# TensorE warm-up at kernel start, reworked filler matmuls in the final norm, and finer output parts

A Trainium2 kernel in raw Bass, reviewed for correctness before it was run.

## The reference

~~~python
import jax, jax.numpy as jnp
from jax import lax
import numpy as np
D_MODEL = 2048
BATCH = 1
SEQ = 256
DEPTH = 1
DEC_BATCH = 1
DEC_SEQ = 64
PAST_LEN = 128
CHUNK = 64
WINDOW = 128
WIN_CHUNKS = WINDOW // CHUNK
HEAD_DIM = 64
ATTN_WIDTH = D_MODEL // 2
N_Q_HEADS = ATTN_WIDTH // HEAD_DIM
N_KV_HEADS = N_Q_HEADS // 4
GQA_GROUP = N_Q_HEADS // N_KV_HEADS
KV_WIDTH = N_KV_HEADS * HEAD_DIM
POOL_WINDOWS = (2, 4, 8, 16)
N_POOL_GROUPS = len(POOL_WINDOWS)
POOL_WIDTH = D_MODEL - ATTN_WIDTH
POOL_GROUP_WIDTH = POOL_WIDTH // N_POOL_GROUPS
POOL_HIST = max(POOL_WINDOWS) - 1
D_FF = 4 * D_MODEL
PLE_DIM = 256
IN_WIDTH = ATTN_WIDTH + 2 * KV_WIDTH + POOL_WIDTH + 2 * D_MODEL
NORM_EPS = 1e-6
MASK_VALUE = -1e30
kernel_name = "chunk_causal_swa_sink_pool_hybrid_step"
def rmsnorm(x, g):
    xf = x.astype(jnp.float32)
    xf = xf * lax.rsqrt(jnp.mean(xf * xf, axis=-1, keepdims=True) + NORM_EPS)
    return (xf * g.astype(jnp.float32)).astype(x.dtype)
def alibi_slopes():
    h = np.arange(1, N_Q_HEADS + 1, dtype=np.float32)
    slopes = np.power(np.float32(2.0), -8.0 * h / N_Q_HEADS).astype(np.float32)
    return jnp.asarray(slopes).reshape(N_KV_HEADS, GQA_GROUP)
def block_attn(q, k, v, q_pos, k_pos, sinks):
    s = jnp.einsum('bnqkgd,bnskd->bnkgqs', q, k).astype(jnp.float32) * (HEAD_DIM ** -0.5)
    dist = jnp.abs(q_pos[:, :, None] - k_pos[:, None, :]).astype(jnp.float32)
    s = s - alibi_slopes()[None, None, :, :, None, None] * dist[None, :, None, None]
    qc = q_pos // CHUNK
    kc = k_pos // CHUNK
    valid = ((k_pos[:, None, :] >= 0)
             & (kc[:, None, :] <= qc[:, :, None])
             & (kc[:, None, :] > qc[:, :, None] - WIN_CHUNKS))
    s = jnp.where(valid[None, :, None, None], s, MASK_VALUE)
    sink = jnp.broadcast_to(sinks.astype(jnp.float32).reshape(N_KV_HEADS, GQA_GROUP)[None, None, :, :, None, None],
                            s.shape[:-1] + (1,))
    probs = jax.nn.softmax(jnp.concatenate([s, sink], axis=-1), axis=-1)[..., :-1]
    return jnp.einsum('bnkgqs,bnskd->bnqkgd', probs.astype(v.dtype), v)
def window_attention(q, k, v, hist_k, hist_v, sinks):
    bsz, L = q.shape[0], q.shape[1]
    if hist_k is None:
        nc = L // CHUNK
        qb = q.reshape(bsz, nc, CHUNK, N_KV_HEADS, GQA_GROUP, HEAD_DIM)
        kc = k.reshape(bsz, nc, CHUNK, N_KV_HEADS, HEAD_DIM)
        vc = v.reshape(bsz, nc, CHUNK, N_KV_HEADS, HEAD_DIM)
        pad = jnp.zeros_like(kc[:, :1])
        kb = jnp.concatenate([jnp.concatenate([pad, kc[:, :-1]], axis=1), kc], axis=2)
        vb = jnp.concatenate([jnp.concatenate([pad, vc[:, :-1]], axis=1), vc], axis=2)
        q_pos = jnp.arange(L, dtype=jnp.int32).reshape(nc, CHUNK)
        k_pos = jnp.concatenate([q_pos - CHUNK, q_pos], axis=1)
        new_k, new_v = k[:, -WINDOW:], v[:, -WINDOW:]
    else:
        qb = q.reshape(bsz, 1, L, N_KV_HEADS, GQA_GROUP, HEAD_DIM)
        k_all = jnp.concatenate([hist_k, k], axis=1)
        v_all = jnp.concatenate([hist_v, v], axis=1)
        kb, vb = k_all[:, None], v_all[:, None]
        q_pos = (PAST_LEN + jnp.arange(L, dtype=jnp.int32))[None]
        k_pos = jnp.concatenate([PAST_LEN - WINDOW + jnp.arange(WINDOW, dtype=jnp.int32),
                                 q_pos[0]])[None]
        new_k, new_v = k_all[:, -WINDOW:], v_all[:, -WINDOW:]
    out = block_attn(qb, kb, vb, q_pos, k_pos, sinks)
    return out.reshape(bsz, L, ATTN_WIDTH), new_k, new_v
def pool_mix(u, hist, pos0):
    L = u.shape[1]
    xp = jnp.concatenate([hist, u], axis=1).astype(jnp.float32)
    cs = jnp.concatenate([jnp.zeros_like(xp[:, :1]), jnp.cumsum(xp, axis=1)], axis=1)
    pos = pos0 + jnp.arange(L, dtype=jnp.int32)
    parts = []
    for g, w in enumerate(POOL_WINDOWS):
        sl = slice(g * POOL_GROUP_WIDTH, (g + 1) * POOL_GROUP_WIDTH)
        total = cs[:, POOL_HIST + 1:, sl] - cs[:, POOL_HIST + 1 - w:POOL_HIST + 1 - w + L, sl]
        cnt = jnp.minimum(w, pos + 1).astype(jnp.float32)
        parts.append(total / cnt[None, :, None])
    mean = jnp.concatenate(parts, axis=-1)
    return (mean - u.astype(jnp.float32)).astype(u.dtype)
def trunk_layer(h, p, hist_k, hist_v, hist_u, pos0, lw):
    bsz, L, _ = h.shape
    n1 = rmsnorm(h, lw['g_mix'])
    z = n1 @ lw['w_in']
    o = np.cumsum([0, ATTN_WIDTH, KV_WIDTH, KV_WIDTH, POOL_WIDTH, D_MODEL, D_MODEL])
    q = z[..., o[0]:o[1]].reshape(bsz, L, N_Q_HEADS, HEAD_DIM)
    k = z[..., o[1]:o[2]].reshape(bsz, L, N_KV_HEADS, HEAD_DIM)
    v = z[..., o[2]:o[3]].reshape(bsz, L, N_KV_HEADS, HEAD_DIM)
    u = z[..., o[3]:o[4]]
    g_a = z[..., o[4]:o[5]]
    g_b = z[..., o[5]:o[6]]
    a, new_k, new_v = window_attention(q, k, v, hist_k, hist_v, lw['sinks'])
    a = a @ lw['w_branch_a']
    if hist_u is None:
        hist_u = jnp.zeros((bsz, POOL_HIST, POOL_WIDTH), u.dtype)
        new_u = u[:, -POOL_HIST:]
    else:
        new_u = jnp.concatenate([hist_u, u], axis=1)[:, -POOL_HIST:]
    d = pool_mix(u, hist_u, pos0).reshape(bsz, L, N_POOL_GROUPS, POOL_GROUP_WIDTH)
    d = jnp.einsum('blgc,gce->blge', d, lw['pool_group_w']).reshape(bsz, L, POOL_WIDTH)
    b = (d * lw['pool_scale']) @ lw['w_branch_b']
    m = jax.nn.sigmoid(g_a) * a + jax.nn.sigmoid(g_b) * b
    h = h + m @ lw['w_out']
    hid = rmsnorm(h, lw['g_mlp']) @ lw['w_up']
    h = h + jnp.square(jax.nn.relu(hid)) @ lw['w_down']
    gate = jax.nn.sigmoid(rmsnorm(h, lw['g_ple']) @ lw['w_ple_gate'])
    e = rmsnorm((p @ lw['w_ple_proj']).astype(h.dtype), lw['g_ple_post'])
    h = h + gate * e
    return h, new_k, new_v, new_u
def setup_inputs(seed: int = 0) -> dict:
    key = jax.random.key(seed)
    ks = jax.random.split(key, 24)
    nrm = lambda k, shape, s=1.0: (jax.random.normal(k, shape, jnp.float32) * s)
    gain = lambda k, shape: 1.0 + 0.1 * jax.random.normal(k, shape, jnp.float32)
    return {
        'x_prompt': nrm(ks[0], (BATCH, SEQ, D_MODEL)),
        'x_sample': nrm(ks[1], (DEC_BATCH, DEC_SEQ, D_MODEL)),
        'cache_k': nrm(ks[2], (DEPTH, DEC_BATCH, WINDOW, N_KV_HEADS, HEAD_DIM)),
        'cache_v': nrm(ks[3], (DEPTH, DEC_BATCH, WINDOW, N_KV_HEADS, HEAD_DIM)),
        'state_pool': nrm(ks[4], (DEPTH, DEC_BATCH, POOL_HIST, POOL_WIDTH)),
        'p_prompt': nrm(ks[5], (DEPTH, BATCH, SEQ, PLE_DIM)),
        'p_sample': nrm(ks[6], (DEPTH, DEC_BATCH, DEC_SEQ, PLE_DIM)),
        'g_mix': gain(ks[7], (DEPTH, D_MODEL)),
        'w_in': nrm(ks[8], (DEPTH, D_MODEL, IN_WIDTH), D_MODEL ** -0.5),
        'attn_sinks': nrm(ks[9], (DEPTH, N_Q_HEADS), 0.5),
        'w_branch_a': nrm(ks[10], (DEPTH, ATTN_WIDTH, D_MODEL), ATTN_WIDTH ** -0.5),
        'pool_group_w': nrm(ks[11], (DEPTH, N_POOL_GROUPS, POOL_GROUP_WIDTH, POOL_GROUP_WIDTH), POOL_GROUP_WIDTH ** -0.5),
        'pool_scale': gain(ks[12], (DEPTH, POOL_WIDTH)),
        'w_branch_b': nrm(ks[13], (DEPTH, POOL_WIDTH, D_MODEL), POOL_WIDTH ** -0.5),
        'w_out': nrm(ks[14], (DEPTH, D_MODEL, D_MODEL), D_MODEL ** -0.5),
        'g_mlp': gain(ks[15], (DEPTH, D_MODEL)),
        'w_up': nrm(ks[16], (DEPTH, D_MODEL, D_FF), D_MODEL ** -0.5),
        'w_down': nrm(ks[17], (DEPTH, D_FF, D_MODEL), D_FF ** -0.5),
        'g_ple': gain(ks[18], (DEPTH, D_MODEL)),
        'w_ple_gate': nrm(ks[19], (DEPTH, D_MODEL, D_MODEL), D_MODEL ** -0.5),
        'w_ple_proj': nrm(ks[20], (DEPTH, PLE_DIM, D_MODEL), PLE_DIM ** -0.5),
        'g_ple_post': gain(ks[21], (DEPTH, D_MODEL)),
        'g_final': gain(ks[22], (D_MODEL,)),
    }
def reference(x_prompt, x_sample, cache_k, cache_v, state_pool, p_prompt, p_sample,
              g_mix, w_in, attn_sinks, w_branch_a, pool_group_w, pool_scale, w_branch_b,
              w_out, g_mlp, w_up, w_down, g_ple, w_ple_gate, w_ple_proj, g_ple_post, g_final):
    hp, hs = x_prompt, x_sample
    kp_l, vp_l, up_l, ksl, vsl, usl = [], [], [], [], [], []
    for i in range(DEPTH):
        lw = {'g_mix': g_mix[i], 'w_in': w_in[i], 'sinks': attn_sinks[i],
              'w_branch_a': w_branch_a[i], 'pool_group_w': pool_group_w[i],
              'pool_scale': pool_scale[i], 'w_branch_b': w_branch_b[i], 'w_out': w_out[i],
              'g_mlp': g_mlp[i], 'w_up': w_up[i], 'w_down': w_down[i], 'g_ple': g_ple[i],
              'w_ple_gate': w_ple_gate[i], 'w_ple_proj': w_ple_proj[i], 'g_ple_post': g_ple_post[i]}
        hp, kp, vp, up = trunk_layer(hp, p_prompt[i], None, None, None, 0, lw)
        hs, kk, vv, uu = trunk_layer(hs, p_sample[i], cache_k[i], cache_v[i], state_pool[i], PAST_LEN, lw)
        kp_l.append(kp); vp_l.append(vp); up_l.append(up)
        ksl.append(kk); vsl.append(vv); usl.append(uu)
    y_prompt = rmsnorm(hp, g_final)
    y_sample = rmsnorm(hs, g_final)
    new_k_prompt = jnp.stack(kp_l, 0)
    new_v_prompt = jnp.stack(vp_l, 0)
    new_pool_prompt = jnp.stack(up_l, 0)
    new_k_sample = jnp.stack(ksl, 0)
    new_v_sample = jnp.stack(vsl, 0)
    new_pool_sample = jnp.stack(usl, 0)
    return (y_prompt, y_sample, new_k_prompt, new_v_prompt, new_pool_prompt,
            new_k_sample, new_v_sample, new_pool_sample)
_drawn_inputs = setup_inputs
def setup_inputs(seed=0):
    import zlib
    import numpy as np
    out = dict(_drawn_inputs(seed))
    spreads = {}
    factors = {'attn_sinks': 8.0, 'g_ple': 4.642}
    for name, (base, spread) in spreads.items():
        noise = np.random.default_rng([zlib.crc32(name.encode()), seed]).standard_normal(out[name].shape)
        drawn = base * np.exp(spread * noise) if base else spread * noise
        out[name] = __import__('jax').numpy.asarray(drawn.astype(out[name].dtype))
    for name, factor in factors.items():
        out[name] = (out[name] * factor).astype(out[name].dtype)
    return out
~~~

## The kernel before

This version passed the check below.

Parts that the change does not touch are left out, as marked.

~~~python
from contextlib import ExitStack, contextmanager
import concourse.bass as bass
from concourse import mybir
ALU = mybir.AluOpType
ACT = mybir.ActivationFunctionType
AX = mybir.AxisListType
F32 = mybir.dt.float32
F32R = mybir.dt.float32r
P = 128
D = 2048
SEQ, DEC = 256, 64
T = DEC + SEQ
CHUNK = 64
HD = 64
NH, NKV = 16, 4
FF = 4 * D
PLE = 256
POOL_W = (16, 8, 4, 2)
HIST = max(POOL_W) - 1
EPS = 1e-6
MASK = -1e30
KD = D // P
KA = KD // 2
KP = PLE // P
NPAIR = NKV * HD // P
QPP = KA // NPAIR
FB = 4
KF = FF // P // FB
TILES = 16
UNIT = TILES * P
HALF = UNIT // 2
RAW = 4
SPLIT = 4
BANKS = 4
AHEAD = 2
SPLIT_AFTER = (6, 12)
U_KV = 0
U_Q = U_KV + 2 * NPAIR
U_U = U_Q + KA
U_POOL = U_U + KA
U_MIX = U_POOL + 1
MIX = 6
U_OUT = U_MIX + KA * MIX
U_P0 = U_OUT + KD
U_MLP = U_P0 + 1
U_P1 = U_MLP + (FB - 1) * 2 * KF
U_LAST = U_P1 + 1
U_GATE = U_LAST + 2 * KF
UNITS = U_GATE + KD
C_U = U_U
C_POOL = U_POOL
C_MIX = C_POOL + KA
C_OUT = C_MIX + KA * 8
C_P0 = C_OUT + KD
C_MLP = C_P0 + KD // 2
C_P1 = C_MLP + (FB - 1) * 2 * KF
C_LAST = C_P1 + KD // 2
C_GATE = C_LAST + 2 * KF
assert RAW == 4 and not any(c % BANKS for c in (C_U, C_POOL, C_MIX, C_OUT, C_P0, C_MLP, C_P1, C_LAST, C_GATE))
KX = 3 * CHUNK + SEQ
NB = T // CHUNK
KEYS = 2 * CHUNK
def window(b):
    return 0 if b == 0 else CHUNK * (b + 1)
PL = 2 * HIST + T
PL_S, PL_P = HIST, 2 * HIST + DEC
GROUPS = [(b, p) for p in range(NPAIR) for b in range(NB)]
NG = len(GROUPS)
STEPS = NG + 3
U_STEP = U_Q + QPP
assert U_STEP + STEPS - 1 == U_POOL
DOUBLINGS = [POOL_W[c * P * len(POOL_W) // (KA * P)].bit_length() - 1 for c in range(KA)]
DOUBLED = [sum(DOUBLINGS[:c + 1]) for c in range(KA)]
@contextmanager
def fours(eng, first, end):
    with eng.Fori(0, (end - first) // 4, 1) as k:
        yield k * 4 + first
LAST_BLOCKS = (0, P, T - P)
LAST_NEW = (0, P, 2 * P)
NL = len(LAST_BLOCKS)
Y_PARTS = ((0, 1), (1, 3), (3, 6), (6, 11), (11, KD))
BUSY = (4 * P, 4 * P, 4 * P, 2 * P, 2 * P, 2 * P, T // 2, T // 2, T, T, T, T)
def small_ready(eng, used, full, u, n, o):
    if o % 4 == 3:
        eng.wait_ge(used, 2 * u + o // 4 + 1)
    else:
        eng.wait_ge(full, 6 * n + 3 * (o // 4) + o % 4 + 1)
def encoder_step(nc, x, cache_k, cache_v, hist, p_in, weights, gains, post_scale, sinks, alibi,
                 inv_count, ident_in, y, kv_prompt, kv_sample, pool_out):
    ctx = ExitStack()
    with ctx:
        def sb(name, cols, dt=F32, on=ctx):
            return on.enter_context(nc.sbuf_tensor(name, [P, cols], dt))
        def psum(name):
            return ctx.enter_context(nc.psum_tensor(name, [P, 512], F32))
        def sem(name):
            return ctx.enter_context(nc.semaphore(name))
        raw = sb("raw", RAW * UNIT)
        w_hi = sb("w_hi", SPLIT * HALF, F32R)
        w_lo = sb("w_lo", SPLIT * HALF, F32R)
        xa_hi, xa_lo = sb("xa_hi", KD * T, F32R), sb("xa_lo", KD * T, F32R)
        h = sb("h", KD * T)
        kx = h[:, KA * T:KA * T + NPAIR * KX]
        vx = h[:, KA * T + NPAIR * KX:KA * T + 2 * NPAIR * KX]
        with ExitStack() as early:
            d_hi, d_lo = sb("d_hi", KA * T, F32R, early), sb("d_lo", KA * T, F32R, early)
            vt = sb("vt", NB * NPAIR * P, F32, early)
            bias = sb("bias", KA * KEYS, F32, early)
            prob = sb("prob", 3 * QPP * KEYS, F32, early)
            prob_t = sb("prob_t", 2 * QPP * P, F32, early)
            odd_sum = prob_t[:, 0:T]
            mx, neg, rs, es, rec = (sb(n, NG * QPP, F32, early) for n in ("mx", "neg", "rs", "es", "rec"))
        xb_hi, xb_lo = sb("xb_hi", KD * T, F32R), sb("xb_lo", KD * T, F32R)
        with ExitStack() as early:
            a_hi, a_lo = sb("a_hi", KA * T, F32R, early), sb("a_lo", KA * T, F32R, early)
            with ExitStack() as earlier:
                q = sb("q", 2 * KA * T, F32, earlier)
            b_hi, b_lo = sb("b_hi", KA * T, F32R, early), sb("b_lo", KA * T, F32R, early)
        e = sb("e", KD * T)
        p_raw = sb("p_raw", KP * T)
        p_hi, p_lo = sb("p_hi", KP * T, F32R), sb("p_lo", KP * T, F32R)
        e_sq = sb("e_sq", T)
# ... lines 123 to 132 left out
        ple = sb("ple", T)
        re = sb("re", T)
        tv = sb("tv", 2 * T)
        sq = sb("sq", 2 * T)
        sumsq, esum = sb("sumsq", T), sb("esum", T)
        r = sb("r", T)
        ones, ident = sb("ones", P), sb("ident", P)
        g_all = sb("g_all", 5 * KD)
        G_MIX, G_MLP, G_PLE, G_POST, G_FIN = range(5)
        pscale = sb("pscale", KA)
        sink = sb("sink", KA)
        def gain(g, c):
            return g_all[:, bass.ds(g * KD + c, 1)]
        def tt(c):
            return bass.ds(c * T, T)
        def duo(t, parity):
            return t[:, parity * T:(parity + 1) * T]
        def x_square(c):
            return duo(tv if c & 2 else sq, c % 2)
        acc = [psum(f"acc{i}") for i in range(BANKS)]
        s_ps, t_ps, o_ps, m_ps = psum("s_ps"), psum("t_ps"), psum("o_ps"), psum("m_ps")
        sums = (m_ps, s_ps)
        raw_in = [sem(f"raw_in{i}") for i in range(RAW)]
        hi_done = sem("hi_done")
        lo_done = sem("lo_done")
        used = sem("used")
        full = sem("full")
        taken = sem("taken")
        first_in = [sem(f"first_in{u}") for u in range(AHEAD)]
        x_in = [sem(f"x_in{i}") for i in range(4)]
        gains_in, const_in = sem("gains_in"), sem("const_in")
        kv_cache = sem("kv_cache")
        h_in = sem("h_in")
        p_loaded = sem("p_loaded")
        out_small = sem("out_small")
        y_out = sem("y_out")
        fill = sem("fill")
        xh, xl = sem("xh"), sem("xl")
        xs = sem("xs")
        xadd, xodd = sem("xadd"), sem("xodd")
        n_mm = sem("n_mm")
        n_var = sem("n_var")
        n_first = sem("n_first")
        n_std = sem("n_std")
        n_r = sem("n_r")
        v_tr, v_copy = sem("v_tr"), sem("v_copy")
        q_zero = sem("q_zero")
        line_a = sem("line_a")
        line_s = sem("line_s")
        dbl = sem("dbl")
        p_d = sem("p_d")
        ph, pl = sem("ph"), sem("pl")
        bh = sem("bh")
        at_qk = sem("at_qk")
        at_s = sem("at_s")
        at_c = sem("at_c")
        at_m = sem("at_m")
        at_e = sem("at_e")
        at_r = sem("at_r")
        at_p = sem("at_p")
        at_t, at_tc = sem("at_t"), sem("at_tc")
        at_o = sem("at_o")
        at_h, at_l = sem("at_h"), sem("at_l")
        ms = sem("ms")
        mv = sem("mv")
        ml = sem("ml")
        fh, fl = sem("fh"), sem("fl")
        fs, fa = sem("fs"), sem("fa")
        hc = sem("hc")
        zero = sem("zero")
        eh, el = sem("eh"), sem("el")
        e_s, e_add = sem("e_s"), sem("e_add")
        uh, ul = sem("uh"), sem("ul")
        gs = sem("gs")
        gv = sem("gv")
        spread = sem("spread")
        yv = sem("yv")
        CONSTS = 16 * 6
        block = ctx.enter_context(nc.Block())
        @block.sync
        def _(sp):
# ... lines 214 to 216 left out
            def load_half(u, half, done):
                cols = half * HALF
                nc.sync.dma_start(raw[:, u * UNIT + cols:u * UNIT + cols + HALF],
                                  weights[u * P:(u + 1) * P, cols:cols + HALF]).then_inc(done, 16)
            def load_x(i):
                part = slice(i * 4 * T, (i + 1) * 4 * T)
                nc.sync.dma_start(h[:, part], x[:, part]).then_inc(x_in[i], 16)
            nc.sync.dma_start(g_all[:, :], gains).then_inc(gains_in, 16)
# ... lines 225 to 245 left out
        def _(pool):
# ... lines 247 to 279 left out
            for c in range(KD):
# ... lines 281 to 285 left out
                nc.gpsimd.tensor_tensor(esum[:, :], esum[:, :], e_sq[:, :], ALU.add).then_inc(e_add, 1)
        @block.tensor
        def _(pe):
            def unit(u, parity, chunk, bank, depth, x_hi, x_lo, moving=None, ready=None, inner=False):
                for t in range(TILES):
# ... lines 291 to 296 left out
                    if ready:
                        ready(o, k)
                    at = (2 * parity + half) * HALF + (t % 8) * P
                    out = acc[(bank + o) % BANKS][:, 0:T]
                    m = moving(o, k) if moving else k
                    nc.tensor.matmul(out, w_hi[:, at:at + P], x_hi[:, m * T:(m + 1) * T], start=k == 0, stop=False)
                    nc.tensor.matmul(out, w_hi[:, at:at + P], x_lo[:, m * T:(m + 1) * T], start=False, stop=False)
                    mm = nc.tensor.matmul(out, w_lo[:, at:at + P], x_hi[:, m * T:(m + 1) * T],
                                          start=False, stop=k == depth - 1)
                    if t % 8 == 7:
# ... lines 307 to 309 left out
            def partition_sum(n, *sources):
                if n >= 2:
                    pe.wait_ge(n_var, n - 1)
                for i, src in enumerate(sources):
                    mm = nc.tensor.matmul(sums[n % 2][:, 0:T], ones[:, :], src,
                                          start=i == 0, stop=i == len(sources) - 1)
                mm.then_inc(n_mm, 1)
            def step(i):
                if 0 <= i - 3 < NG:
                    g = i - 3
                    b, p = GROUPS[g]
                    pe.wait_ge(at_tc, g + 1)
                    if g:
                        pe.wait_ge(at_l, g)
                    src = prob_t[:, (g % 2) * QPP * P:(g % 2 + 1) * QPP * P].rearrange(
                        "k (c s t) -> k c s t", c=QPP, s=2)
                    for side in range(2):
                        at = (b * NPAIR + p) * P + side * HD
                        out = o_ps[side * HD:(side + 1) * HD, 0:QPP * CHUNK].rearrange("d (c t) -> d c t", c=QPP)
                        mm = nc.tensor.matmul(out, vt[:, at:at + HD], src[:, :, side, :], start=True, stop=True)
                    mm.then_inc(at_o, 1)
                if 0 <= i - 2 < NG:
                    g = i - 2
                    pe.wait_ge(at_p, g + 1)
                    if g:
                        pe.wait_ge(at_tc, g)
                    for c in range(QPP):
                        at = ((g % 3) * QPP + c) * KEYS
                        mm = nc.tensor.transpose(t_ps[:, c * P:(c + 1) * P], prob[:, at:at + KEYS], ident[:, :])
                    mm.then_inc(at_t, 1)
                if i < NG:
                    b, p = GROUPS[i]
                    if i:
                        pe.wait_ge(at_s, i)
                    else:
                        pe.wait_ge(v_copy, 3)
                    if b == 0:
                        pe.wait_ge(taken, U_Q + (p + 1) * QPP)
                    kc = p * KX + window(b)
                    for c in range(QPP):
                        qc = ((p * QPP + c) * NB + b) * P
                        mm = nc.tensor.matmul(s_ps[:, c * KEYS:(c + 1) * KEYS], q[:, qc:qc + P],
                                              kx[:, kc:kc + KEYS], start=True, stop=True)
                    mm.then_inc(at_qk, 1)
            for u in range(U_KV, U_STEP):
                unit(u, u % 2, u, u % BANKS, KD, xa_hi, xa_lo,
                     ready=(lambda o, k: pe.wait_ge(xl, k + 1)) if u == 0 else None)
                if u == 2:
                    pe.wait_ge(xadd, KD // 2)
                    pe.wait_ge(xodd, KD // 2 + 1)
                    partition_sum(0, sumsq[:, :], odd_sum)
            pe.wait_ge(taken, U_Q)
            pe.wait_ge(kv_cache, 32)
            pe.wait_ge(const_in, CONSTS)
            for n in range(NB * NPAIR):
                b, p = divmod(n, NPAIR)
                at = p * KX + window(b)
                mm = nc.tensor.transpose((s_ps, t_ps, o_ps)[n // 4][:, (n % 4) * P:(n % 4 + 1) * P],
                                         vx[:, at:at + KEYS], ident[:, :])
                if n % 4 == 3 or n == NB * NPAIR - 1:
                    mm.then_inc(v_tr, 1)
            for u in range(U_STEP, U_POOL):
                unit(u, u % 2, u, u % BANKS, KD, xa_hi, xa_lo)
                step(u - U_STEP)
            unit(U_POOL, U_POOL % 2, C_POOL, 0, 2, d_hi, d_lo, moving=lambda o, k: o // 2 * 2 + k,
                 ready=lambda o, k: pe.wait_ge(pl, o // 2 * 2 + k + 1), inner=True)
            step(STEPS - 1)
            with pe.Fori(0, KA // 2, 1) as j:
                for g in range(2):
                    u, c, par = j * (2 * MIX) + (U_MIX + g * MIX), j * 16 + (C_MIX + g * 8), U_MIX + g * MIX
                    for s in range(4):
                        unit(u + s, (par + s) % 2, c + s, s, KD, xa_hi, xa_lo)
                    pe.wait_ge(at_l, NG)
                    unit(u + 4, (par + 4) % 2, c + 4, 0, KA, a_hi, a_lo)
                    unit(u + 5, (par + 5) % 2, c + 6, 2, KA, b_hi, b_lo)
            with fours(pe, U_OUT, U_P0) as u:
                for s in range(4):
                    unit(u + s, (U_OUT + s) % 2, u + (s + C_OUT - U_OUT), s, KD, xb_hi, xb_lo,
                         ready=(lambda o, k: pe.wait_ge(ml, 2 + k + 1)) if s == 0 else None)
            def embed(u, chunk):
                unit(u, u % 2, chunk, 0, KP, p_hi, p_lo, moving=lambda o, k: k,
                     ready=lambda o, k: pe.wait_ge(el, k + 1), inner=True)
            embed(U_P0, C_P0)
            pe.wait_ge(fa, 2 + KD)
            partition_sum(1, sumsq[:, :])
            def up_down(u0, c0, n, at, between=None):
                with fours(pe, 0, KF) as i:
                    for s in range(4):
                        unit(i + u0 + s, (at + s) % 2, i + c0 + s, s, KD, xa_hi, xa_lo,
                             ready=(lambda o, k: pe.wait_ge(fl, k + 1)) if s == 0 else None)
                if between:
                    between()
                with fours(pe, 0, KF) as i:
                    for s in range(4):
                        unit(i + u0 + (KF + s), (at + s) % 2, i + c0 + (KF + s), s, KF, xb_hi, xb_lo,
                             ready=(lambda o, k: pe.wait_ge(ul, n + (2 + k + 1))) if s == 0 else None)
            with pe.Fori(0, FB - 1, 1) as b:
                up_down(b * (2 * KF) + U_MLP, b * (2 * KF) + C_MLP, b * KF, U_MLP)
            embed(U_P1, C_P1)
            def embedding_sum():
                pe.wait_ge(e_add, KD)
                partition_sum(2, esum[:, :])
            up_down(U_LAST, C_LAST, (FB - 1) * KF, U_LAST, embedding_sum)
            def gate(u, s, ready=None):
                unit(u + s, (U_GATE + s) % 2, u + (s + C_GATE - U_GATE), s, KD, xa_hi, xa_lo, ready=ready)
            for s in range(4):
                gate(U_GATE, s, (lambda o, k: pe.wait_ge(fl, KD + k + 1)) if s == 0 else None)
                if s == 0:
                    pe.wait_ge(fa, 2 + 2 * KD)
                    partition_sum(3, sumsq[:, :])
            with fours(pe, U_GATE + 4, UNITS) as u:
                for s in range(4):
                    gate(u, s)
            pe.wait_ge(fa, 2 + 3 * KD - 1)
            for i, at in enumerate(LAST_BLOCKS):
                mm = nc.tensor.matmul(m_ps[:, i:i + 1], sumsq[:, at:at + P], ones[:, 0:1], start=True, stop=True)
            mm.then_inc(n_mm, 1)
            for i, cols in enumerate(BUSY):
                nc.tensor.matmul((o_ps, s_ps)[i % 2][:, 0:cols], w_hi[:, 0:P], xa_hi[:, 0:cols], start=True, stop=True)
            pe.wait_ge(fs, 3 * KD)
            for i, at in enumerate(LAST_BLOCKS):
                last = (KD - 1) % 2 * T + at
                mm = nc.tensor.matmul(t_ps[:, i:i + 1], sq[:, last:last + P], ones[:, 0:1], start=True, stop=True)
            mm.then_inc(n_mm, 1)
            pe.wait_ge(n_r, 4 * 5)
            for i, at in enumerate(LAST_BLOCKS):
                new = LAST_NEW[i]
                mm = nc.tensor.matmul(s_ps[:, new:at + P], last_r[:, i:i + 1].broadcast_to([P, P]),
                                      ident[:, new - at:P], start=True, stop=True)
            mm.then_inc(spread, 1)
        @block.scalar
        def _(act):
            def split(u, at, halves=range(2)):
                slot = at % RAW
                for half in halves:
                    in_halves = isinstance(u, int) and u < AHEAD
                    if in_halves and half == 0:
                        act.wait_ge(first_in[u], 16)
                    elif half == 0 or in_halves:
                        act.wait_ge(raw_in[slot], rounds(u, at))
                    if not (isinstance(u, int) and u < AHEAD):
                        act.wait_ge(used, 2 * u + (half - SPLIT + 1))
                    dst = (2 * (at % 2) + half) * HALF
                    src = slot * UNIT + half * HALF
                    nc.scalar.activation(w_hi[:, dst:dst + HALF], raw[:, src:src + HALF],
                                         ACT.Copy).then_inc(hi_done, 1)
            def rounds(u, at):
                return 4 * u + (16 - 4 * (at % RAW))
            def ahead(u, at, halves=range(2)):
                split(u + AHEAD, at + AHEAD, halves)
            def root(n, var, out, cols=T):
                act.wait_ge(n_var, n + 1)
                nc.scalar.activation(out[:, 0:cols], var[:, 0:cols], ACT.Sqrt).then_inc(n_std, 1)
            act.wait_ge(hc, 2)
            nc.scalar.activation(sg[:, 0:1], ones[:, 0:1], ACT.Sqrt)
            split(0, 0, [0])
            act.wait_ge(gains_in, 16)
            for c in range(KD):
                if c % 4 == 0:
                    act.wait_ge(x_in[c // 4], 16)
                nc.scalar.activation(xa_hi[:, tt(c)], h[:, tt(c)], ACT.Copy, scale=gain(G_MIX, c)).then_inc(xh, 1)
                if c == 7:
                    split(0, 0, [1])
            split(1, 1)
            for c in range(KD):
# ... lines 475 to 488 left out
            act.wait_ge(kv_cache, 32)
            for n, line in enumerate((kx, vx)):
                lv = line.rearrange("p (n k) -> p n k", n=NPAIR)
                for dst, cols in ((kv_sample, lv[:, :, 0:KEYS]), (kv_prompt, lv[:, :, KX - KEYS:KX])):
                    nc.scalar.dma_start(dst[n].rearrange("(n p) k -> p n k", p=P), cols).then_inc(out_small, 16)
            for n, bank in enumerate((s_ps, t_ps, o_ps)):
                act.wait_ge(v_tr, n + 1)
                m = min(4, NB * NPAIR - 4 * n) * P
                nc.scalar.activation(vt[:, 4 * n * P:4 * n * P + m], bank[:, 0:m], ACT.Copy).then_inc(v_copy, 1)
            def step(i):
                if 0 <= i - 3 < NG:
# ... lines 500 to 502 left out
                    dst = a_hi[:, :].rearrange("p (c t) -> p c t", c=KA)[:, p * QPP:(p + 1) * QPP,
                                                                         b * CHUNK:(b + 1) * CHUNK]
                    nc.scalar.activation(dst, o_ps[:, 0:QPP * CHUNK].rearrange("p (c t) -> p c t", c=QPP),
                                         ACT.Copy).then_inc(at_h, 1)
                if 0 <= i - 2 < NG:
                    g = i - 2
                    act.wait_ge(at_t, g + 1)
                    if g >= 2:
                        act.wait_ge(at_o, g - 1)
                    nc.scalar.activation(prob_t[:, (g % 2) * QPP * P:(g % 2 + 1) * QPP * P], t_ps[:, :],
                                         ACT.Copy).then_inc(at_tc, 1)
                if i < NG:
                    act.wait_ge(at_m, i + 1)
                    for c in range(QPP):
                        at = ((i % 3) * QPP + c) * KEYS
                        n = i * QPP + c
                        nc.scalar.activation(prob[:, at:at + KEYS], prob[:, at:at + KEYS], ACT.Exp,
                                             bias=neg[:, n:n + 1], accum_out=rs[:, n:n + 1])
                    mine = slice(i * QPP, (i + 1) * QPP)
                    nc.scalar.activation(es[:, mine], es[:, mine], ACT.Exp).then_inc(at_e, 1)
            def pool_high(c):
# ... lines 524 to 529 left out
            for u in range(U_U, U_POOL):
# ... lines 531 to 536 left out
                act.wait_ge(taken, C_U + c + 1)
                for m, at in enumerate((PL_S + DEC - HIST, PL - HIST)):
                    ins = nc.scalar.activation(tail[:, (2 * c + m) * HIST:(2 * c + m + 1) * HIST],
                                               line[:, at:at + HIST], ACT.Copy)
# ... lines 541 to 579 left out
            def out_chunks(first, end):
                with fours(act, first, end) as i:
                    for s in range(4):
                        ahead(i + (U_OUT + s), U_OUT + s)
                        act.wait_ge(taken, i + (C_OUT + s + 1))
                        finish(i + s, i + s, G_MLP, xa_hi, s % 2)
            out_chunks(0, KD - 4)
            act.wait_ge(p_loaded, 16)
# ... lines 588 to 609 left out
            def last_down(first, end):
                with fours(act, first, end) as i:
                    for s in range(4):
                        ahead(i + (U_LAST + KF + s), U_LAST + KF + s)
                        act.wait_ge(taken, i + (C_LAST + KF + s + 1))
                        finish(i + (KD + s), i + s, G_PLE, xa_hi, s % 2)
            last_down(0, 4)
            root(2, esum, re)
# ... lines 618 to 641 left out
            root(4, last_var, last_r, NL)
            for i, (a, z) in enumerate(Y_PARTS):
                act.wait_ge(yv, i + 1)
                nc.scalar.dma_start(y[:, a * T:z * T], h[:, a * T:z * T]).then_inc(y_out, 16)
            act.wait_ge(y_out, 16 * len(Y_PARTS))
        @block.vector
        def _(dve):
            def split(u, at, halves=range(2)):
                for half in halves:
                    dve.wait_ge(hi_done, 2 * u + (half + 1))
                    dst = (2 * (at % 2) + half) * HALF
                    src = (at % RAW) * UNIT + half * HALF
                    nc.vector.tensor_tensor(w_lo[:, dst:dst + HALF], raw[:, src:src + HALF],
                                            w_hi[:, dst:dst + HALF], ALU.subtract).then_inc(lo_done, 1)
            def ahead(u, at, halves=range(2)):
                split(u + AHEAD, at + AHEAD, halves)
            def factor(n, var, out, cols=T):
                inverse_root(n, var, out, cols)
                newton(n, var, out, cols)
            def inverse_root(n, var, out, cols=T):
                dve.wait_ge(n_mm, n + 1)
                mean = nc.vector.tensor_scalar(var[:, 0:cols], sums[n % 2][:, 0:cols], 1.0 / D, EPS, ALU.mult, ALU.add)
                if n == 4:
                    mean.then_inc(n_first, 1)
                    dve.wait_ge(n_first, 1)
                    dve.wait_ge(n_mm, n + 2)
                    mean = nc.vector.scalar_tensor_tensor(out=var[:, 0:cols], in0=t_ps[:, 0:cols], scalar=1.0 / D,
                                                          in1=var[:, 0:cols], op0=ALU.mult, op1=ALU.add)
                mean.then_inc(n_var, 1)
                dve.wait_ge(n_std, n + 1)
                nc.vector.reciprocal(out[:, 0:cols], out[:, 0:cols]).then_inc(n_r, 1)
            def newton(n, var, out, cols=T):
                v, f = var[:, 0:cols], out[:, 0:cols]
                dve.wait_ge(n_r, 4 * n + 1)
                nc.vector.tensor_tensor(v, v, f, ALU.mult).then_inc(n_r, 1)
                dve.wait_ge(n_r, 4 * n + 2)
                nc.vector.scalar_tensor_tensor(out=v, in0=v, scalar=-0.5, in1=f,
                                               op0=ALU.mult, op1=ALU.mult).then_inc(n_r, 1)
                dve.wait_ge(n_r, 4 * n + 3)
                nc.vector.scalar_tensor_tensor(out=f, in0=v, scalar=1.5, in1=f,
                                               op0=ALU.add, op1=ALU.mult).then_inc(n_r, 1)
                dve.wait_ge(n_r, 4 * n + 4)
            def clear_sum(n):
                nc.vector.memset(sumsq[:, :], 0.0).then_inc(zero, 1)
                dve.wait_ge(zero, n + 1)
            nc.vector.memset(ones[:, :], 1.0).then_inc(hc, 2)
            dve.wait_ge(hc, 2)
            nc.vector.memset(sumsq[:, :], 0.0).then_inc(fill, 1)
            nc.vector.memset(esum[:, :], 0.0).then_inc(ml, 2)
            dve.wait_ge(ml, 2)
            nc.vector.memset(pline[:, PL_P - HIST:PL_P], 0.0).then_inc(fa, 2)
            nc.vector.memset(pline[:, PL + PL_P - HIST:PL + PL_P], 0.0).then_inc(ul, 2)
            dve.wait_ge(fill, 1)
            dve.wait_ge(fa, 2)
            dve.wait_ge(ul, 2)
            split(0, 0, [0])
            for c in range(KD):
                dve.wait_ge(xh, c + 1)
                nc.vector.scalar_tensor_tensor(out=xa_lo[:, tt(c)], in0=h[:, tt(c)], scalar=gain(G_MIX, c),
                                               in1=xa_hi[:, tt(c)], op0=ALU.mult, op1=ALU.subtract).then_inc(xl, 1)
                if c == 7:
                    split(0, 0, [1])
            split(1, 1)
            for c in range(0, KD, 2):
                dve.wait_ge(xs, c + 1)
                if c:
                    dve.wait_ge(xadd, c // 2)
                nc.vector.tensor_tensor(sumsq[:, :], sumsq[:, :], x_square(c), ALU.add).then_inc(xadd, 1)
                if c in SPLIT_AFTER:
                    ahead(SPLIT_AFTER.index(c), SPLIT_AFTER.index(c))
            for line in (kx, vx):
                nc.vector.memset(line.rearrange("p (n k) -> p n k", n=NPAIR)[:, :, 2 * CHUNK:3 * CHUNK], 0.0)
            inverse_root(0, sumsq, r)
            ahead(2, 2, [0])
            newton(0, sumsq, r)
            for n, line in enumerate((kx, vx)):
                for p in range(NPAIR):
                    u = n * NPAIR + p
                    dve.wait_ge(used, 2 * u + 2)
                    at = p * KX
                    nc.vector.tensor_tensor(line[:, at + CHUNK:at + 2 * CHUNK], acc[u][:, 0:DEC], r[:, 0:DEC], ALU.mult)
                    nc.vector.tensor_tensor(line[:, at + 3 * CHUNK:at + KX], acc[u][:, DEC:T], r[:, DEC:T],
                                            ALU.mult).then_inc(taken, 1)
                    if u == 0:
                        ahead(2, 2, [1])
                    if u == 3:
                        ahead(3, 3)
            clear_sum(0)
            def queries(u):
                dve.wait_ge(used, 2 * u + 2)
                at = (u - U_Q) * 2 * T
                for side in range(2):
                    rows = slice(side * HD, (side + 1) * HD)
                    ins = nc.vector.tensor_tensor(
                        q[rows, at:at + 2 * T].rearrange("p (b s t) -> p b s t", b=NB, s=2)[:, :, side, :],
                        acc[u % BANKS][rows, 0:T].rearrange("p (b t) -> p b t", b=NB),
                        r[rows, :].rearrange("p (b t) -> p b t", b=NB), ALU.mult)
                ins.then_inc(taken, 1)
                ahead(u, u)
# ... lines 741 to 748 left out
            def step(i):
                if 0 <= i - 3 < NG:
                    g = i - 3
                    b, p = GROUPS[g]
                    dve.wait_ge(at_h, g + 1)
                    rows, cols = slice(p * QPP, (p + 1) * QPP), slice(b * CHUNK, (b + 1) * CHUNK)
                    nc.vector.tensor_tensor(a_lo[:, :].rearrange("p (c t) -> p c t", c=KA)[:, rows, cols],
                                            o_ps[:, 0:QPP * CHUNK].rearrange("p (c t) -> p c t", c=QPP),
                                            a_hi[:, :].rearrange("p (c t) -> p c t", c=KA)[:, rows, cols],
                                            ALU.subtract).then_inc(at_l, 1)
                if 0 <= i - 1 < NG:
                    g = i - 1
                    mine = slice(g * QPP, (g + 1) * QPP)
                    dve.wait_ge(at_e, g + 1)
                    link(nc.vector.tensor_tensor(rs[:, mine], rs[:, mine], es[:, mine], ALU.add))
                    nc.vector.reciprocal(rec[:, mine], rs[:, mine]).then_inc(at_r, 1)
                if i < NG:
                    b, p = GROUPS[i]
                    mine = slice(i * QPP, (i + 1) * QPP)
                    pg = prob[:, (i % 3) * QPP * KEYS:(i % 3 + 1) * QPP * KEYS]
                    pg3 = pg.rearrange("p (c k) -> p c k", c=QPP)
# ... lines 770 to 772 left out
                    nc.vector.scalar_tensor_tensor(
                        out=pg, in0=s_ps[:, :], scalar=HD ** -0.5,
                        in1=bias[:, p * QPP * KEYS:(p + 1) * QPP * KEYS], op0=ALU.mult, op1=ALU.add).then_inc(at_s, 1)
                    dve.wait_ge(at_s, i + 1)
# ... lines 777 to 875 left out
            def out_chunks(first, end):
                with fours(dve, first, end) as i:
                    for s in range(4):
# ... lines 879 to 882 left out
                        ahead(i + (U_OUT + s), U_OUT + s)
                        finish(c, c, G_MLP, xa_hi, xa_lo, s % 2)
            out_chunks(0, KD - 4)
            for k in range(KP):
# ... lines 887 to 918 left out
            def last_down(first, end):
                with fours(dve, first, end) as i:
                    for s in range(4):
# ... lines 922 to 924 left out
                        ahead(i + (U_LAST + KF + s), U_LAST + KF + s)
                        finish(i + (KD + s), i + s, G_PLE, xa_hi, xa_lo, s % 2)
            last_down(0, 4)
            inverse_root(2, esum, re)
# ... lines 929 to 963 left out
            dve.wait_ge(spread, 1)
            for a, z in Y_PARTS:
                part = h[:, a * T:z * T].rearrange("p (c t) -> p c t", c=z - a)
                nc.vector.tensor_tensor(part, part, s_ps[:, 0:T].unsqueeze(1).broadcast_to([P, z - a, T]),
                                        ALU.mult).then_inc(yv, 1)
def _tiles(w, np):
# ... lines 970 to 976 left out
def kernel(**inputs):
# ... lines 978 to 981 left out
    heads = [8 * p + 4 * s + c for p in range(NPAIR) for c in range(QPP) for s in range(2)]
    qcols = np.concatenate([np.arange(hd * HD, (hd + 1) * HD) for hd in heads])
    width = KA * P // len(POOL_W)
    pcols = np.arange(KA * P).reshape(len(POOL_W), width)[::-1].ravel()
    w_in = a["w_in"][0]
    o = np.cumsum([0, NH * HD, NKV * HD, NKV * HD, KA * P, D, D])
    part = [w_in[:, o[n]:o[n + 1]] for n in range(6)]
    ga, gb = _units(part[4], np), _units(part[5], np)
# ... lines 990 to 1006 left out
    def feature_major(s, p):
        t = np.concatenate([s, p]).T
        return np.ascontiguousarray(t.reshape(-1, P, T).transpose(1, 0, 2)).reshape(P, -1)
    def cols(v):
        return v.reshape(-1, P).T
    slope = np.power(np.float32(2.0), np.float32(-8.0) * np.arange(1, NH + 1, dtype=np.float32) / NH)
# ... lines 1013 to 1019 left out
    def cached(c):
        return c[0, 0].reshape(KEYS, NKV * HD)[CHUNK:].T
    arrays = {
        "x": feature_major(a["x_sample"][0], a["x_prompt"][0]),
# ... lines 1024 to 1026 left out
        "weights": weights,
        "gains": np.concatenate([cols(a["g_mix"][0]), cols(a["g_mlp"][0]), cols(a["g_ple"][0]),
                                 cols(a["g_ple_post"][0]), cols(a["g_final"])], axis=1),
        "post_scale": cols(a["pool_scale"][0][pcols]), "sinks": sinks, "alibi": alibi, "inv_count": inv_count,
        "ident_in": np.eye(P, dtype=np.float32),
    }
# ... lines 1033 to 1036 left out
    for name, v in arrays.items():
        v = np.ascontiguousarray(v)
        sent[f"in_{name}"] = v
        args[name] = nc.dram_tensor(f"in_{name}", v.shape, mybir.dt.from_np(v.dtype), kind="ExternalInput").ap()
    for name, shape in outs.items():
        args[name] = nc.dram_tensor(f"out_{name}", shape, F32, kind="ExternalOutput").ap()
    encoder_step(nc, **args)
    got = run_bass_kernel_spmd(nc, [sent], core_ids=[0]).results[0]
    yt = got["out_y"].reshape(P, KD, T).transpose(2, 1, 0).reshape(T, D)
    def rows(v):
        return v.T.reshape(1, 1, KEYS, NKV, HD)
    pool = got["out_pool_out"].reshape(P, KA, 2, HIST).transpose(2, 3, 1, 0).reshape(2, 1, 1, HIST, KA * P)
    pool = pool[..., np.argsort(pcols)]
    kp, ks = got["out_kv_prompt"], got["out_kv_sample"]
    res = (yt[DEC:].reshape(1, SEQ, D), yt[:DEC].reshape(1, DEC, D), rows(kp[0]), rows(kp[1]), pool[1],
           rows(ks[0]), rows(ks[1]), pool[0])
    return tuple(np.ascontiguousarray(v) for v in res)
~~~

## The change

The change keeps the PE clock up at both ends of the kernel. At the start, VectorE clears part of `w_lo` and PE runs `WARM` throwaway matmuls on those zeros into `t_ps` and `o_ps` while the first weights and activations load. In the last norm, the `BUSY` list gives way to filler matmuls of several shapes, plus five more before the final spread. `Y_PARTS` becomes nine smaller pieces so that the output DMAs start earlier and overlap the last multiplies.

~~~diff
--- before.py
+++ after.py
@@ -77,10 +77,10 @@
         yield k * 4 + first
 LAST_BLOCKS = (0, P, T - P)
 LAST_NEW = (0, P, 2 * P)
 NL = len(LAST_BLOCKS)
-Y_PARTS = ((0, 1), (1, 3), (3, 6), (6, 11), (11, KD))
-BUSY = (4 * P, 4 * P, 4 * P, 2 * P, 2 * P, 2 * P, T // 2, T // 2, T, T, T, T)
+Y_PARTS = ((0, 1), (1, 2), *((c, c + 2) for c in range(2, KD, 2)))
+WARM = 14
 def small_ready(eng, used, full, u, n, o):
     if o % 4 == 3:
         eng.wait_ge(used, 2 * u + o // 4 + 1)
     else:
@@ -169,8 +169,9 @@
         fill = sem("fill")
         xh, xl = sem("xh"), sem("xl")
         xs = sem("xs")
         xadd, xodd = sem("xadd"), sem("xodd")
+        cleared = sem("cleared")
         n_mm = sem("n_mm")
         n_var = sem("n_var")
         n_first = sem("n_first")
         n_std = sem("n_std")
@@ -350,8 +351,12 @@
                         qc = ((p * QPP + c) * NB + b) * P
                         mm = nc.tensor.matmul(s_ps[:, c * KEYS:(c + 1) * KEYS], q[:, qc:qc + P],
                                               kx[:, kc:kc + KEYS], start=True, stop=True)
                     mm.then_inc(at_qk, 1)
+            pe.wait_ge(cleared, 1)
+            for i in range(WARM):
+                nc.tensor.matmul((t_ps, o_ps)[i % 2][:, :], w_lo[:, HALF:HALF + P], w_lo[:, HALF:HALF + 4 * P],
+                                 start=True, stop=True)
             for u in range(U_KV, U_STEP):
                 unit(u, u % 2, u, u % BANKS, KD, xa_hi, xa_lo,
                      ready=(lambda o, k: pe.wait_ge(xl, k + 1)) if u == 0 else None)
                 if u == 2:
@@ -423,15 +428,23 @@
             pe.wait_ge(fa, 2 + 3 * KD - 1)
             for i, at in enumerate(LAST_BLOCKS):
                 mm = nc.tensor.matmul(m_ps[:, i:i + 1], sumsq[:, at:at + P], ones[:, 0:1], start=True, stop=True)
             mm.then_inc(n_mm, 1)
-            for i, cols in enumerate(BUSY):
-                nc.tensor.matmul((o_ps, s_ps)[i % 2][:, 0:cols], w_hi[:, 0:P], xa_hi[:, 0:cols], start=True, stop=True)
+            for m in (P - 1, P // 2):
+                for i in range(3):
+                    nc.tensor.matmul((o_ps, t_ps)[i % 2][0:m, 0:T], w_hi[:, 0:m], xa_hi[:, 0:T], start=True, stop=True)
+            for i in range(3):
+                nc.tensor.matmul((o_ps, t_ps)[i % 2][:, 0:T], w_hi[:, 0:2 * P:2], xa_hi[:, 0:T], start=True, stop=True)
+            for i in range(4):
+                rows = slice(i % 2 * HD, (i % 2 + 1) * HD)
+                nc.tensor.matmul((o_ps, t_ps)[i % 2][:, 0:T], w_hi[rows, 0:P], xa_hi[rows, 0:T], start=True, stop=True)
             pe.wait_ge(fs, 3 * KD)
             for i, at in enumerate(LAST_BLOCKS):
                 last = (KD - 1) % 2 * T + at
                 mm = nc.tensor.matmul(t_ps[:, i:i + 1], sq[:, last:last + P], ones[:, 0:1], start=True, stop=True)
             mm.then_inc(n_mm, 1)
+            for i in range(5):
+                nc.tensor.matmul(o_ps[:, :], w_hi[:, 0:P], xa_hi[:, 0:4 * P], start=True, stop=True)
             pe.wait_ge(n_r, 4 * 5)
             for i, at in enumerate(LAST_BLOCKS):
                 new = LAST_NEW[i]
                 mm = nc.tensor.matmul(s_ps[:, new:at + P], last_r[:, i:i + 1].broadcast_to([P, P]),
@@ -683,8 +696,9 @@
                 dve.wait_ge(n_r, 4 * n + 4)
             def clear_sum(n):
                 nc.vector.memset(sumsq[:, :], 0.0).then_inc(zero, 1)
                 dve.wait_ge(zero, n + 1)
+            nc.vector.memset(w_lo[:, HALF:HALF + 4 * P].bitcast(F32), 0.0).then_inc(cleared, 1)
             nc.vector.memset(ones[:, :], 1.0).then_inc(hc, 2)
             dve.wait_ge(hc, 2)
             nc.vector.memset(sumsq[:, :], 0.0).then_inc(fill, 1)
             nc.vector.memset(esum[:, :], 0.0).then_inc(ml, 2)
~~~

## The check

The check is the build for the chip, then a run in the instruction-level simulator with its race detector on. The run must end, and the outputs must be finite and agree with the reference within bounds. The ways it can end:

A. it passes
B. a data race: two accesses to the same memory (SBUF, PSUM or DRAM) that nothing orders, a PSUM bank conflict among them
C. a semaphore race: a wait that different increments can meet, or an increment or clear that is not ordered with a wait and can change what the wait sees
D. deadlock or hang: instructions wait on each other for ever, whether the build finds the cycle, the simulator stops, or the run times out
E. NaN or inf turns up in an output or on the way
F. wrong values: finite, but they differ from the reference by more than the check allows
G. a read of memory that was never written or still holds another tile's data, or an access out of bounds
H. the build refuses the kernel: no space, an operand or instruction that the hardware rules do not allow, or a check of the builder such as low-precision accumulation
I. the chip stops the program with an error

## The review, before the run

**Warm-up operand in `w_lo` (highest risk).**
- `UNIT` is 2048 and `HALF` is 1024. The 14 warm-up matmuls read `w_lo[:, HALF:HALF + P]` and `w_lo[:, HALF:HALF + 4 * P]`, which is columns 1024 to 1535.
- The clear comes first: the memset does `.then_inc(cleared, 1)` and PE does `pe.wait_ge(cleared, 1)`. The read after write is ordered.
- The next writer is VectorE's `split(0, 0, [1])`, after `c == 7`. Its `dst = (2 * (at % 2) + half) * HALF` is 1024, so it writes columns 1024 to 2047. That covers every column the warm-up reads.

What would make that write wait for PE:
- VectorE itself waits on `hc`, `ml`, `fill`, `fa`, `ul`, `hi_done` and `xh` up to 8. None of these comes from PE at that point.
- `hi_done >= 2` comes from ScalarE's `split(0, 0, [1])`. For `u < AHEAD` that path skips `act.wait_ge(used, ...)` and waits only on `raw_in[0]`, a load.
- `xh` depends on `gains_in` and `x_in`, which are also loads.
- The warm-up matmuls carry no `then_inc`. PE's first signal comes in unit 0, later in its stream, and VectorE does not read it here.

So PE's reads and VectorE's write of 512 shared columns have no happens-before edge. In time the warm-up probably ends first. It is 7168 moving columns, about 6 µs at 1.2 GHz if one column passes per cycle, while VectorE waits for eight x chunks. Elapsed time is not ordering, though. The steady state guards this hazard through `used`, then `hi_done`, but the first two units were exempt because nothing used to read their slots earlier. The numbers would still be right, since the warm-up results are discarded, but a race detector should object.

**VectorE write after write on the same columns.** The memset precedes the `ones` memset, whose `hc` increment VectorE waits for. Safe.

**Warm-up PSUM.** `t_ps` and `o_ps` are next written by PE's own V transposes, and ScalarE reads them only after `v_tr`. Safe.

**Tail fillers.**
- They write `o_ps` and `t_ps`. The last earlier readers were released by `at_tc` and `at_l`, which PE waited on to `NG`.
- `t_ps[:, i:i + 1]` is then rewritten by PE in program order with `start=True`, before the second `n_mm`.
- The five later matmuls touch only `o_ps`, so VectorE's read of `t_ps` in `inverse_root(4)` is undisturbed. `m_ps` is not touched.
- `w_hi` columns 0 to 255 and `xa_hi` were written long before, and the old fillers used `w_hi` columns 0 to 127 and `xa_hi`. Safe, as far as the visible lines show.

**Build legality.**
- The row halves start at 0 and 64, and every output is at most 512 fp32 columns, one bank.
- Less certain are 127 stationary columns, a stationary step of 2 and half-height operands, all in `F32R`.
- The warm-up operand is also produced through `.bitcast(F32)` but consumed as `F32R`. A builder rule about how float32r operands are produced could refuse it.

**Output parts.** `Y_PARTS` is (0,1), (1,2), (2,4) … (14,16): nine parts covering all 16 chunks once. `yv` reaches 9. ScalarE waits for `i + 1` per part and finally for `16 * len(Y_PARTS)` = 144. The loops on both engines use the same tuple. Safe.

**Semaphores and hang.** `cleared` has one increment and one wait. VectorE's memset waits on nothing, so PE cannot stall there.

**Numerics.** No filler result is read. The final multiplies are the same elements, grouped differently.

Least trusted place: the reuse of `w_lo[:, HALF:HALF + 4 * P]` by `split(0, 0, [1])` with no signal from the warm-up.

Chances: A 15%, B 66%, C 1%, D 1%, E 1%, F 1%, G 1%, H 13%, I 1%.

Forecast: B.

## The result

The version failed with a data race.

~~~text
RaceCondition: Single-core race (core 0)
WRITE(w_lo) without proper synchronization with prior op READ(w_lo) which is PE instruction #14, but this WRITE is only synchronized with PE instructions through #0.
Prior Instruction I-341 :  PE Matmult out=[dt.float32@o_ps_set:[[512, 128], [1, 512]]] in=[dt.float32r@w_lo_set+1024:[[4096, 128], [1, 512]], dt.float32r@w_lo_set+1024:[[4096, 128], [1, 128]]] start_tensor_calc=True stop_tensor_calc=True tile_size=(128, 128) tile_position=(0, 0) 
Current Instruction I-6215 : DVE TensorTensor wait:S[hi_done]>=2 out=[dt.float32r@w_lo_set+1024:[[4096, 128], [1, 1024]]] in=[dt.float32@raw_set+1024:[[8192, 128], [1, 1024]], dt.float32r@w_hi_set+1024:[[4096, 128], [1, 1024]]] op=AluOpType.subtract  update:S[lo_done]++1
~~~

## The repair

A later version passed the same check. Against the failing version:

~~~diff
--- before.py
+++ after.py
@@ -348,19 +348,19 @@
                         pe.wait_ge(taken, U_Q + (p + 1) * QPP)
                     kc = p * KX + window(b)
                     for c in range(QPP):
                         qc = ((p * QPP + c) * NB + b) * P
                         mm = nc.tensor.matmul(s_ps[:, c * KEYS:(c + 1) * KEYS], q[:, qc:qc + P],
                                               kx[:, kc:kc + KEYS], start=True, stop=True)
                     mm.then_inc(at_qk, 1)
             pe.wait_ge(cleared, 1)
             for i in range(WARM):
-                nc.tensor.matmul((t_ps, o_ps)[i % 2][:, :], w_lo[:, HALF:HALF + P], w_lo[:, HALF:HALF + 4 * P],
+                nc.tensor.matmul((t_ps, o_ps)[i % 2][:, :], d_lo[:, 0:P], d_lo[:, 0:4 * P],
                                  start=True, stop=True)
             for u in range(U_KV, U_STEP):
                 unit(u, u % 2, u, u % BANKS, KD, xa_hi, xa_lo,
                      ready=(lambda o, k: pe.wait_ge(xl, k + 1)) if u == 0 else None)
                 if u == 2:
                     pe.wait_ge(xadd, KD // 2)
                     pe.wait_ge(xodd, KD // 2 + 1)
                     partition_sum(0, sumsq[:, :], odd_sum)
             pe.wait_ge(taken, U_Q)
@@ -691,19 +691,19 @@
                 nc.vector.scalar_tensor_tensor(out=v, in0=v, scalar=-0.5, in1=f,
                                                op0=ALU.mult, op1=ALU.mult).then_inc(n_r, 1)
                 dve.wait_ge(n_r, 4 * n + 3)
                 nc.vector.scalar_tensor_tensor(out=f, in0=v, scalar=1.5, in1=f,
                                                op0=ALU.add, op1=ALU.mult).then_inc(n_r, 1)
                 dve.wait_ge(n_r, 4 * n + 4)
             def clear_sum(n):
                 nc.vector.memset(sumsq[:, :], 0.0).then_inc(zero, 1)
                 dve.wait_ge(zero, n + 1)
-            nc.vector.memset(w_lo[:, HALF:HALF + 4 * P].bitcast(F32), 0.0).then_inc(cleared, 1)
+            nc.vector.memset(d_lo[:, 0:4 * P].bitcast(F32), 0.0).then_inc(cleared, 1)
             nc.vector.memset(ones[:, :], 1.0).then_inc(hc, 2)
             dve.wait_ge(hc, 2)
             nc.vector.memset(sumsq[:, :], 0.0).then_inc(fill, 1)
             nc.vector.memset(esum[:, :], 0.0).then_inc(ml, 2)
             dve.wait_ge(ml, 2)
             nc.vector.memset(pline[:, PL_P - HIST:PL_P], 0.0).then_inc(fa, 2)
             nc.vector.memset(pline[:, PL + PL_P - HIST:PL + PL_P], 0.0).then_inc(ul, 2)
             dve.wait_ge(fill, 1)
             dve.wait_ge(fa, 2)
~~~

## Which parts matter

Each of these was run through the same check:

- only the part of the repair at lines 357 to 357 (from `nc.tensor.matmul((t_ps, o_ps)[i % 2][:, :], w_lo[:, HALF:HALF + P], w_`) of the failing version: read memory that it had not written, or went out of bounds ("RuntimeError: Attempt to read data for sbuf tensor d_lo (id: 13) accessed memory that's uninitialized")
- only the part of the repair at lines 700 to 700 (from `nc.vector.memset(w_lo[:, HALF:HALF + 4 * P].bitcast(F32), 0.0).then_in`) of the failing version: read memory that it had not written, or went out of bounds ("RuntimeError: Attempt to read data for sbuf tensor w_lo (id: 8) accessed memory that's uninitialized")

## Why

**The fault.** `split(0, 0, [1])` on VectorE overwrites the warm-up operand, and nothing makes it wait for the warm-up matmuls.

- The warm-up loop on PE reads `w_lo[:, HALF:HALF + P]` and `w_lo[:, HALF:HALF + 4 * P]`. With `HALF` = 1024 these are columns 1024 to 1151 and 1024 to 1535.
- In VectorE's `split`, `u` = 0, `at` = 0 and `half` = 1 give `dst = (2 * (at % 2) + half) * HALF` = 1024. The write covers columns 1024 to 2047, and its wait is `hi_done >= 2 * 0 + (1 + 1)` = 2.
- The tool's current instruction is exactly this: a subtract with `wait:S[hi_done]>=2`, output at `w_lo_set+1024`, 1024 columns.
- The prior instruction reads `w_lo_set+1024` and writes `o_ps`. Its number, 14, and its bank fit the last warm-up trip: `WARM` is 14, and the fourteenth trip has `i` = 13, which selects `o_ps` through `i % 2`.

**Why no edge exists.** Only one direction is ordered. The memset's `.then_inc(cleared, 1)` and `pe.wait_ge(cleared, 1)` put the clear before the matmuls. On the way back:

- The warm-up matmuls carry no `then_inc`.
- VectorE has so far waited only on its own setup semaphores, on `hi_done` and on `xh`.
- ScalarE raises `hi_done` for units 0 and 1 without the `used` wait, because of `if not (isinstance(u, int) and u < AHEAD)`.

The visible waits behind those two semaphores lead to loads and to VectorE's setup, never to PE. Hence the words "only synchronized with PE instructions through #0".

That exemption was sound before the change, when no PE instruction read the first two units' slots before their data arrived. The warm-up added an earlier reader.

**What the repair does.** It moves the warm-up operand to `d_lo`, in two lines: the matmul operands and the memset. `d_lo` has `KA * T` = 2560 columns, so 512 fit. It holds data that PE consumes at `U_POOL`, behind `pl`.

The first writer of `w_lo` columns 1024 to 2047 is now the split itself, with no earlier reader to overtake. `d_lo` must be overwritten too, but the code that does so is in omitted lines. The visible VectorE code before the attention phase already waits on PE, for example `dve.wait_ge(used, 2 * u + 2)` in the K/V loop and in `queries`. A VectorE write placed after those waits is ordered behind a PE instruction that follows the warm-up in PE's program order. The passing run shows that the whole is ordered.

This is a cure: the conflicting pair no longer exists. It adds no wait to the critical start.

**Which parts matter.** The two lines are needed together. With only the matmul line, PE reads a `d_lo` that nothing has cleared, and the simulator reports an uninitialised read of `d_lo`. With only the memset line, PE still reads `w_lo`, which is now uncleared, and the same error names `w_lo`. Neither partial run says anything about the race itself, since each stopped on an uninitialised read.

The repair leaves the rest of the change as it was: the tail fillers of odd shapes, the five extra matmuls before the spread, and the nine `Y_PARTS`. All of these passed with it, so they had no part in the failure. The `.bitcast(F32)` clear of an `F32R` buffer also passed.

**Not settled.** Whether the overwrite would in fact have come before the last warm-up read is not shown; the report is about missing order. A semaphore from the last warm-up matmul to VectorE before `split(0, 0, [1])` should also order the pair, at the price of making that split wait for the warm-up. That is not run.

## On a chip

By the code, no output should change: an overtaking write would merely change the operands of matmuls whose results in `t_ps` and `o_ps` are never read, and the split weights would still be written correctly. No chip run was shown.

## The review in hindsight

The review forecast B and named the right pair: the warm-up reads of `w_lo` and the write in `split(0, 0, [1])`. The deciding step was to list every semaphore VectorE had waited on and follow each to its source: "None of these comes from PE at that point." It then followed `hi_done` into ScalarE and found that units below `AHEAD` skip the `used` wait. The tool's wait on `hi_done` and its "through #0" confirm that chain.

It also refused to let an elapsed-time estimate stand in for order: "Elapsed time is not ordering, though."

Its main reserve was that the builder might refuse the `F32R` shapes or the bitcast clear. The failing version reached the simulator, and the repaired version kept the tail fillers and the same form of clear and passed. The conclusions on the tail, the output parts and `cleared` also agree with the passing run.

## What to carry to other kernels

When throwaway work borrows a buffer, check both directions: the clear before the read, and the read before the buffer's first real write. Pay most attention to first trips that skip a reuse wait because nothing used to read the slot before them; a new early reader takes away the ground for that exemption. A discarded result does not exempt its operand reads from the race detector, and the operands of a plain matmul, as here, must still be initialised. Borrowing a buffer whose first real write comes much later, behind signals that the reading engine raises after its reads, can remove the conflict without a new wait.
